# A change to a kernel

A Trainium2 kernel in raw Bass. Each change is traced through the code before it is run; then its result is given, and at the end why.

## The inputs

From the reference program:

~~~python
D_MODEL = 1024
BATCH = 1
SEQ = 512
DEPTH = 2
N_META = 16
NORM_EPS = 1e-6
SSM_D_INNER = 2 * D_MODEL
SSM_HEAD_DIM = 64
SSM_HEADS = SSM_D_INNER // SSM_HEAD_DIM
SSM_GROUPS = 4
SSM_HEADS_PER_GROUP = SSM_HEADS // SSM_GROUPS
SSM_STATE = 128
SSM_CONV = 4
SSM_CHUNK = 256
SSM_CONV_DIM = SSM_D_INNER + 2 * SSM_GROUPS * SSM_STATE
SSM_IN_DIM = SSM_D_INNER + SSM_CONV_DIM + SSM_HEADS
SB_HEAD_DIM = 64
SB_HEADS = D_MODEL // SB_HEAD_DIM
SB_WIDTH = SB_HEADS * SB_HEAD_DIM
SB_Q_BLOCK = 128
D_FF = 256 * ((8 * D_MODEL // 3 + 255) // 256)
FFN_CONV = 3
HEAD_DIM = 64
FOX_HEADS = 8
RET_HEADS = 8
FOX_WIDTH = FOX_HEADS * HEAD_DIM
RET_WIDTH = RET_HEADS * HEAD_DIM
EVEN_MIX_WIDTH = FOX_WIDTH + RET_WIDTH
FOX_Q_BLOCK = 128
RET_CHUNK = 128
EVEN_SIZES = (FOX_WIDTH, FOX_WIDTH, FOX_WIDTH, FOX_HEADS, RET_WIDTH, RET_WIDTH, RET_WIDTH, EVEN_MIX_WIDTH)
EVEN_IN = sum(EVEN_SIZES)
EVEN_SPLITS = tuple(int(v) for v in np.cumsum(EVEN_SIZES)[:-1])
NSA_HEADS = 16
def setup_inputs(seed=0):
    out = dict(first_inputs(seed))
    for name, value in second_inputs(seed + 1).items():
        if name != "x":
            out[name + "_2"] = value
    return out
def setup_inputs(seed=0):
    import zlib
    import numpy as np
    out = dict(_drawn_inputs(seed))
    spreads = {}
    factors = {'kv_norm': 4.857,
     'sb_norm': 8.0,
     'ffn_norm': 2.926,
     'ffn_conv_b': 2.876,
     'even_b_f_2': 42.352,
     'even_gn_g_2': 2.894,
     'odd_norm_g_2': 3.478,
     'odd_b_gate_2': 7.019,
     'odd_pe_k_2': 8.0,
     'odd_pe_v_2': 3.523}
    for name, (base, spread) in spreads.items():
        noise = np.random.default_rng([zlib.crc32(name.encode()), seed]).standard_normal(out[name].shape)
        drawn = base * np.exp(spread * noise) if base else spread * noise
        out[name] = jnp.asarray(drawn.astype(out[name].dtype))
    for name, factor in factors.items():
        out[name] = (out[name] * factor).astype(out[name].dtype)
    return out
~~~

## The kernel

This version passes the check below. Parts that the changes do not touch are left out, as marked.

~~~python
from contextlib import ExitStack
import numpy as np
import concourse.bass as bass
from concourse import mybir
F32 = mybir.dt.float32
ACT = mybir.ActivationFunctionType
ALU = mybir.AluOpType
AX = mybir.AxisListType
P = 128
D = 1024
KD = D // P
META = 16
S = 512
L = META + S
LH = L // 2
SKIP = META - 2
L1 = L - SKIP
BANK = 512
# ... lines 19 to 21 left out
GROUPS = 4
# ... lines 23 to 31 left out
FOXH = 8
RETH = 8
# ... lines 34 to 37 left out
R = 4
SLOT = 2048
PIECES = 4
DK = FT // 2
FIRST = 3
WEIGHT_GAIN = {"sbv": "kv_norm", "sbk": "kv_norm", "sbq": "sb_norm"}
# ... lines 44 to 63 left out
def ssd_order():
    def projections(g):
        return [("B", g, 0), ("C", g, 0)] + [("x", g, j) for j in range(4)]
    def through(g, tiles):
        out = [("carry", g, 0)]
        then = [("z", g + 1, 0), ("bt", g + 1, 0)] if g + 1 < GROUPS else []
# ... lines 70 to 88 left out
        last = g == GROUPS - 1
# ... lines 90 to 119 left out
STREAM = [("ssd", len(SSD_UNITS)), ("ffn0a", 11), ("down0a", 8), ("ffn0b", 11), ("down0b", 8),
# ... lines 121 to 123 left out
          ("ev_z", 4), ("eout", 4),
          ("od_q", 4), ("od_kc", 1), ("od_vc", 1), ("od_ks", 1), ("od_kw", 1), ("od_vs", 1),
          ("od_vw", 1), ("od_z", 4), ("ck", 2), ("cv", 2), ("oout", 4)]
TILES = [("ssd", len(SSD_M)), ("ffn0a", 22), ("down0a", 8), ("ffn0b", 22), ("down0b", 8),
# ... lines 128 to 134 stand in the diff
SBU = 3 * SBH // 2
SBW = 1360
TOP = 17.0
# ... lines 138 to 144 stand in the diff
ODD_TILES = [[(0, 3, 0)], [(0, 2, 0), (0, 0, 384)], [(1, 3, 0)], [(1, 2, 0), (1, 0, 384)], [(0, 1, 0), (1, 1, 256)]]
def bases(pairs):
# ... lines 147 to 154 left out
H0 = {}
# ... lines 156 to 169 left out
def build(nc, x_in, stream, down, params_in, tables_in, out):
    ctx = ExitStack()
    with ctx:
        def sb(name, shape):
            return ctx.enter_context(nc.sbuf_tensor(name, shape, F32))
# ... lines 175 to 182 left out
        def sem(name):
            if name not in sems:
                sems[name] = ctx.enter_context(nc.semaphore(name))
            return sems[name]
# ... lines 187 to 189 left out
        uT, uT_at = sb_at("uT", [P, KD, L])
        sq = sb("sq", [P, 2, L])
        sd = sb("sd", [P, L])
        rstd = sd
        ARENA = 30864
        HS = 2
# ... lines 196 to 201 left out
        PC = ctx.enter_context(nc.psum_tensor("PC", [P, 2, BANK], F32))
        PD = ctx.enter_context(nc.psum_tensor("PD", [P, 2, BANK], F32))
# ... lines 204 to 229 left out
        def r32(ap, first=None):
            for at, cols, t in rounded[ap.tensor.name]:
                if at == first or first is None and at <= ap.offset < at + cols:
                    return bass.AP(tensor=t, offset=ap.offset - at if at else ap.offset,
                                   ap=((cols, P),) + tuple(ap.ap)[1:])
# ... lines 235 to 237 left out
        uhs = uh[:, :, 0:S]
# ... lines 239 to 242 left out
        def raw_slot(n):
            return ring[:, n % HS, :]
        def rest_slot(n):
            return ring[:, HS + n % HS, :]
        def high_slot(n):
            return arena[:, HRING + n % HS * SLOT:HRING + (n % HS + 1) * SLOT]
# ... lines 249 to 258 left out
        ident, ones = prm("ident"), prm("ones")
# ... lines 260 to 274 left out
        raw_ready = [sem(f"raw_ready{r}") for r in range(HS)]
# ... lines 276 to 302 left out
        def signal(eng, *what):
            eng.drain()
            for s in what:
                eng.sem_inc(s, 1)
# ... lines 307 to 319 left out
        ssd = carve([("Xs", 2, 4, L), ("YH", 4, L), ("Zs", 4, L), ("Bs", L), ("Cs", 2, L), ("acs", L), ("pick", 32),
                     ("dtT", 5, 32), ("acsT", 5, 32), ("w2", 5, 32), ("dC", 5, 32),
                     ("Btok", 5, P), ("Gm", 4, P), ("Gm0", 16), ("S", 4, 512), ("Dm", 2, 512), ("L0", HPG, 16),
                     ("raw", CONV - 1 + L), ("cv", 2, L), ("ea", 1), ("xdt", 5, 512), ("xw2", 4, 512),
                     ("GA", L)])
# ... lines 325 to 329 left out
        sums = PC[:, :, :].rearrange("p a b -> p (a b)")[:, V0:V0 + L]
# ... lines 331 to 355 left out
        def sb_out(j):
            return PD[:, :, :].rearrange("p a b -> p (a b)")[:, 2 * BANK - L:2 * BANK]
        vT = arena[:, sbm["W"].offset:sbm["W"].offset + KD * L].rearrange("p (k l) -> p k l", k=KD)
# ... lines 359 to 365 stand in the diff
            kind, _, part = MIX[n]
            ret = kind == "ret"
            tiles = ([(0, 0)], [(1, 0), (3, 384)], [(2, 0)]) if ret else ([(3, 0)], [(2, 0), (0, 384)], [(1, 0)])
            return [(a, at, S - P * a if ret else P * (a + 1)) for a, at in tiles[part]]
        def mix_x_of(n):
            return ev["X"][:, sum(mix_before(n)) % 4, :, :]
        def mix_s(n, e):
            return PS[n % 2][:, e * BANK:(e + 1) * BANK]
        od = carve([("q", 8, S), ("z", 8, S), ("A2", 2, NG, 16, CB + 2), ("ksd", NG, S), ("kwd", NG, S), ("vs", 4, 256), ("vw", 4, 256),
                    ("gates", 48, 4), ("cmp_bias", NH, P), ("h1", 2, P), ("h1v", 2, NG, 4, CB), ("kcmp", P),
                    ("hb", 4), ("mxc", 16), ("rsc", 16), ("cfc", 16), ("cg", NH, 4), ("nm", 4, 4), ("rs", 4, 4),
                    ("gap", 60), ("Vbd", NG, 256), ("PT", 2, 2, S), ("PTc", S)])
# ... lines 378 to 400 left out
        uv = uT[:, :, 0:S]
# ... lines 402 to 414 left out
        def _(sp):
            def load_stage(stage, n, first_unit=0):
# ... lines 417 to 420 left out
                def load(it, r, first):
# ... lines 422 to 429 left out
                    else:
# ... lines 431 to 442 left out
                        elif n_ >= R:
                            sp.wait_ge(ps_full, used_up(U0[stage] + r - R))
# ... lines 445 to 447 left out
                if stage == "ssd":
                    load(0, 1, True)
                    sp.dma_start(par[:, PAR_A:], params_in[:, PAR_A:]).then_inc(sem("loaded_b"), 16)
# ... lines 451 to 465 left out
            sp.dma_start(par[:, 0:PAR_A], params_in[:, 0:PAR_A]).then_inc(loaded, 16)
            sp.dma_start(raw_slot(0), stream[0:1, :, :].rearrange("a p n -> (a p) n")).then_inc(raw_ready[0], 16)
            for k in range(0, KD, 2):
# ... lines 469 to 484 stand in the diff
                    for which, (raw, moved) in enumerate((("kc", 1), ("vc", 1), ("ks", 0), ("kw", 0))):
                        sp.wait_ge(sem("odk_full"), 2 * which + 2)
                        for gg in range(NG):
                            src = odr[raw][DH * (gg % 2):DH * (gg % 2) + DH, gg // 2, :]
                            if moved:
                                dst = od["A2"][:, which, gg, :, :].rearrange("p j c -> p (j c)")
                                w = CB + 2
                                sp.dma_start(dst[0:DH, :], src).then_inc(sem("dup"), 16)
                                sp.dma_start(dst[DH:P, 0:15 * w], src[:, w:16 * w]).then_inc(sem("dup"), 16)
                                sp.dma_start(dst[DH:P, 15 * w:15 * w + CB], src[:, 1:1 + CB]).then_inc(sem("dup"), 16)
                            else:
                                dst = od["ksd" if raw == "ks" else "kwd"][:, gg, :]
                                sp.dma_start(dst[0:DH, :], src).then_inc(sem("dup"), 16)
                                sp.dma_start(dst[DH:P, :], src).then_inc(sem("dup"), 16)
                if stage == "od_z":
                    sp.wait_ge(sem("dup"), 16 * 10 * NG)
# ... lines 501 to 503 left out
            for k in range(0, KD, 2):
                sp.wait_ge(sem("out_full"), k + 2)
                sp.dma_start(out.rearrange("p (k l) -> p k l", k=KD)[:, k:k + 2, :], uv[:, k:k + 2, :]).then_inc(stored, 16)
            sp.wait_ge(stored, 16 * KD // 2)
        @block.tensor
        def _(pe):
# ... lines 510 to 534 left out
            def project(stage, it, per, j, r, k_n, mcol, moving, high=None, ready=None, within=None, tile=None):
                if tile is None:
                    tile = ssd_tile(j) if stage == "ssd" else tile_of(stage, j)
                width = moving.shape[2]
                v0 = first_column(width)
                cut = lambda w: w[:, 0:k_n * (DK * P if k_n == DK else SLOT) // k_n].rearrange("p (k m) -> p k m", k=k_n)
                w = cut(rest_slot(H0[stage] + r) if high is not None else ring[:, slot_of(stage, r), :])
                for k in range(k_n):
                    if within and k == k_n - 1:
                        within()
                    if ready:
                        pe.wait_ge(ready[0], (ready[1][k] if isinstance(ready[1], list) else ready[1] + k) + 1)
                    for a, b in pieces(width):
                        out_, first, last_ = tile[:, v0 + a:v0 + b], k == 0, k == k_n - 1
                        if high is None:
                            last = mm(out_, w[:, k, mcol:mcol + P], moving[:, k, a:b], start=first, stop=last_)
                        else:
                            wh = cut(high_slot(H0[stage] + r))
                            last = three(out_, w[:, k, mcol:mcol + P], wh[:, k, mcol:mcol + P], moving[:, k, a:b],
                                         high[:, k, a:b], first, last_)
                return last
            def unit_ready(stage, it, r):
                if stage in RUN_OF:
                    done, value = rest_done(H0[stage] + r)
                    pe.wait_ge(done, it * R + value)
                else:
                    pe.wait_ge(w_ready[slot_of(stage, r)], 16 * it + 16 * (nth_plain(stage, r) // R + 1))
            def project_units(stage, units, moving, high=None, ready=None, within=None):
                first = units[0] if isinstance(units, range) else 0
                for r in units if isinstance(units, range) else range(units):
                    unit_ready(stage, 0, r)
                    for m in range(2):
                        acquire(pe, stage, 0, 2 * R, 2 * r + m)
                        new = r == first and m == 0
                        project(stage, 0, 2 * R, 2 * r + m, r, KD, m * P, moving, high, ready if new else None,
                                within if new else None).then_inc(ps_full, 1)
# ... lines 571 to 775 left out
            def sb_sums(u):
                def add(e, a, w, rhs):
# ... lines 778 to 818 left out
            project_units("wo", 4, ol[:, :, SKIP:], oh[:, :, SKIP:], (sem("oT_full"), 0))
# ... lines 820 to 827 left out
            for x in "fr":
                project_units(f"ev_q{x}", 2, uv, uhs, (u_full, U_BASE["even"]) if x == "f" else None,
                              (lambda: stats("even", S, True)) if x == "f" else None)
                project_units(f"ev_k{x}", 2, uv, uhs)
# ... lines 832 to 855 stand in the diff
                    for e in range(2):
                        rows = slice(DH * e, DH * e + DH)
                        q, k = ev["q"][rows, tile, :], ev["k"][rows, tile, :]
                        st, mv = (k[:, a * P:(a + 1) * P], q[:, a * P:S]) if ret else (q[:, a * P:(a + 1) * P], k[:, 0:w])
                        last = mm(mix_s(n, e)[:, at:at + w], st, mv, start=m == 0, stop=True, skip_group_check=m > 0)
                if not ret:
                    for e in range(2):
                        for a, at, w in mix_parts(n):
                            last = mm(mix_s(n, e)[:, at + w - P:at + w], ident_b[:, :], hidden_b[:, :], start=False,
                                      stop=True, skip_group_check=True)
                last.then_inc(sem("mix_s"), 1)
# ... lines 867 to 876 left out
            def fox_outputs(n):
# ... lines 878 to 881 left out
                if part == 0 and t:
                    pe.wait_ge(sem("y_raw"), 2 * t - 1)
# ... lines 884 to 890 left out
                if part == 2:
                    last.then_inc(sem("fo_full"), 1)
            def ret_outputs(n):
                _, t, part = MIX[n]
                pe.wait_ge(sem("rt_x"), mix_before(n)[1] + 1)
                if part == 0 and t:
                    pe.wait_ge(sem("gl_full"), t)
                for i, at, w in mix_parts(n):
                    for e in range(2):
                        last = mm(PD[DH * e:DH * e + DH, 1, i * P:S], ev["vr"][:, i, (2 * t + e) * DH:(2 * t + e + 1) * DH],
                                  mix_x_of(n)[:, e, at:at + w], start=part == 0, stop=True, skip_group_check=True)
                if part == 2:
                    last.then_inc(sem("ro_full"), 1)
# ... lines 904 to 915 stand in the diff
                        ret_outputs(n)
                    elif MIX[n][0] == "fox":
                        fox_transposes(n)
                if n + 3 < len(MIX):
# ... lines 920 to 929 stand in the diff
            pe.wait_ge(sem("wf_full"), 2)
# ... lines 931 to 943 left out
            for which, stage in enumerate(("ck", "cv")):
                for hid in range(2):
# ... lines 946 to 949 left out
                    for l2 in range(16):
# ... lines 951 to 958 stand in the diff
                    last = mm(PC[:, 0, 0:P], prm("wk2").rearrange("p (a m) -> p a m", a=2)[:, hid, :], od["h1"][:, hid, :],
# ... lines 960 to 962 left out
                pe.wait_ge(sem("zs_full"), 15)
# ... lines 964 to 968 left out
            def odd_scores(n):
                kind, t, u = ODD[n]
# ... lines 971 to 1010 left out
            def odd_outputs(n):
# ... lines 1012 to 1014 left out
                if n == 0:
                    pe.wait_ge(sem("od_full"), 5)
                    pe.wait_ge(sem("zs_full"), 16)
# ... lines 1018 to 1021 left out
                for branch, a, at, w in odd_tiles(n):
                    for b in range(a + 1):
                        for e in range(2):
                            last = mm(PD[DH * e:DH * e + DH, t % 2, a * P:(a + 1) * P],
                                      od["vw" if branch else "vs"][:, b, g * DH:(g + 1) * DH],
                                      od["PT"][:, f % 2, e, at + b * P:at + (b + 1) * P],
                                      start=u == 0 and t % 2 == 0 and b == 0, stop=True,
# ... lines 1029 to 1043 stand in the diff
                if n < len(ODD):
                    odd_transposes(n)
# ... lines 1046 to 1051 left out
            project_units("oout", 4, yl, yh, (sem("y_full"), 8))
            stats("last", S)
        @block.scalar
        def _(act):
            A = nc.scalar.activation
            act.wait_ge(loaded, 16)
            def hand_over(name, h, k, high=None):
                width = h.shape[2]
                act.wait_ge(h_upd, H_BASE[name] + k + 1)
                if high is not None:
                    A(r32(high[:, k, 0:width]), h[:, k, :], ACT.Copy, scale=gain_of(name, k)).then_inc(sem("uh_full"), 1)
# ... lines 1063 to 1096 left out
            def high_part(stage, it, r):
# ... lines 1098 to 1103 left out
                act.wait_ge(raw_ready[h % HS], it * (R // HS) * 16 + 16 * (h // HS + 1))
                if real in WEIGHT_GAIN:
                    for k in range(KD):
                        cols = slice(256 * k, 256 * k + 256)
                        last = A(r32(high_slot(h)[:, cols]), raw_slot(h)[:, cols], ACT.Copy,
                                 scale=prm(WEIGHT_GAIN[real])[:, k:k + 1])
                    last.then_inc(sem("high_full"), 1)
                else:
                    A(r32(high_slot(h)[:, 0:width]), raw_slot(h)[:, 0:width], ACT.Copy).then_inc(sem("high_full"), 1)
            def high_first(stage):
                for r in range(HS):
# ... lines 1115 to 1120 stand in the diff
                    high_next(stage, 0, r)
                    if each:
# ... lines 1123 to 1125 left out
            for k in range(KD):
                if k % 2 == 0:
                    act.wait_ge(sem(f"x_in{k // 2}"), 16)
                A(r32(uh[:, k, :]), hT[:, k, :], ACT.Copy, scale=prm("ssd_norm")[:, k:k + 1]).then_inc(sem("uh0_full"), 1)
                if k >= 2:
                    act.wait_ge(sem("sum_seen"), k - 1)
                A(sq[:, k % 2, :], hT[:, k, :], ACT.Square).then_inc(sem("square_full"), 1)
# ... lines 1133 to 1287 left out
            def silu_z(stage, z, base, n=8):
                for j in range(n):
                    act.wait_ge(sem("zs_full"), base + j + 1)
# ... lines 1291 to 1306 stand in the diff
                        for m, (a, at, w) in enumerate(mix_parts(n)):
                            x = mix_x_of(n)[:, e, at:at + w]
                            c = 2 * e + m
                            A(x, x, ACT.Exp, bias=ev["nm"][:, f % 4, c:c + 1], scale=-1.0,
                              accum_out=ev["rs"][:, f % 4, c:c + 1])
                        signal(act, sem("fx_e"))
            def fox_copy(n):
# ... lines 1314 to 1316 left out
                A(ev["PT"][:, f % 2, 1, 0:used], PC[:, 1, 0:used], ACT.Copy).then_inc(sem("fx_c1"), 1)
# ... lines 1318 to 1343 stand in the diff
            act.wait_ge(sem("g_full"), 1)
# ... lines 1345 to 1351 left out
            for which, stage in enumerate(("ck", "cv")):
                for hid in range(2):
# ... lines 1354 to 1361 left out
                    else:
                        A(od["h1v"][:, hid, 0, :, :], t[:, 0:CB].unsqueeze(1).to_broadcast([P, 4, CB]), ACT.Silu, bias=b_)
                        for g in range(1, NG):
# ... lines 1365 to 1374 stand in the diff
            nc.scalar.preload_act_table_set("natural_log_exp_and_others")
            def odd_exp(n):
# ... lines 1377 to 1382 left out
                for e in range(2):
                    for m, (_, _, at, w) in enumerate(odd_tiles(n)):
# ... lines 1385 to 1397 stand in the diff
                    return
                act.wait_ge(sem("ns_t"), 2 * f + 2)
# ... lines 1400 to 1406 stand in the diff
            for i in range(4):
                rows = slice(CB * i, CB * (i + 1))
                A(od["Vbd"][rows, :, i * DH:(i + 1) * DH], PD[rows, 0, 0:256].rearrange("p (g d) -> p g d", g=NG), ACT.Copy)
# ... lines 1410 to 1412 left out
            for n in range(len(ODD) + 3):
# ... lines 1414 to 1417 left out
                if n >= 3 and ODD[n - 3][0] == "pair" and ODD[n - 3][2] == 4:
                    t = ODD[n - 3][1]
                    act.wait_ge(sem("ny_raw"), t + 1)
                    A(r32(yh[:, t, :], 0), sq[:, t % 2, 0:S], ACT.Copy).then_inc(sem("ny_high"), 1)
# ... lines 1422 to 1426 left out
        def _(dve):
# ... lines 1428 to 1476 left out
            def scaled(stage, n, dst, width, scale=None, done=None, each=None, then=None, at=0):
                v0 = first_column(width)
                for j in range(n):
                    tile_wait(dve, stage, 0, 2, j)
                    t = tile_of(stage, j)[:, v0:v0 + width]
                    if scale is None:
                        V.tensor_tensor(dst[:, j, 0:width], t, rstd[:, 0:width], ALU.mult).then_inc(free_of(stage, j), 1)
                    else:
                        V.scalar_tensor_tensor(dst[:, j, 0:width], t, scale, rstd[:, at:at + width], ALU.mult, ALU.mult
                                               ).then_inc(free_of(stage, j), 1)
                    if each:
                        signal(dve, each)
                    if then:
                        then(j)
                if done:
                    signal(dve, done)
# ... lines 1493 to 1687 left out
            def gained_rest(n):
                stage, r = gained[n]
                dve.wait_ge(sem("high_full"), H0[stage] + r + 1)
                rest, raw, top = (slot(H0[stage] + r) for slot in (rest_slot, raw_slot, high_slot))
                for k in range(KD):
                    cut = slice(256 * k, 256 * k + 256)
# ... lines 1694 to 1711 left out
            def ffn_dve(i):
# ... lines 1713 to 1735 left out
                def scale(r, m):
# ... lines 1737 to 1791 left out
            scaled("sbq", 8, sbm["qT"][:, :, SKIP:], L1, DH ** -0.5, sem("qkv_full"),
                   then=lambda j: gained_rest(10 + j // 2) if j in (1, 3) else None, at=SKIP)
# ... lines 1794 to 1796 left out
                    V.tensor_scalar(sbm["A"][:, e, sb_zone(u)], sb_z(u, e), TOP, None, ALU.min).then_inc(sem("z_top"), 1)
# ... lines 1798 to 1800 left out
                    V.tensor_tensor(sbm["SP"][:, e, sb_zone(u)], sb_z(u, e), sbm["A"][:, e, sb_zone(u)], ALU.max
                                    ).then_inc(sem("sp_full2"), 1)
# ... lines 1803 to 1838 left out
            V.tensor_tensor_scan(ev["negc"][0:FOXH, :], fone, fl, 0.0, ALU.mult, ALU.add)
            signal(dve, sem("negc_full"))
            evacuate_v("ev_vf", 2, ev["vf"], done=sem("ev_full"))
            scaled("ev_qr", 4, ev["q"][:, 4:8, :], S, done=sem("ev_full"))
            scaled("ev_kr", 4, ev["k"][:, 4:8, :], S, done=sem("ev_full"))
# ... lines 1844 to 1846 left out
            def centred(t):
# ... lines 1848 to 1851 left out
                V.scalar_tensor_tensor(v3, total.unsqueeze(2).to_broadcast([P, RETH, DH]), -1.0 / DH, v3,
                                       ALU.mult, ALU.add).then_inc(sem("ev_full"), 1)
            def residual_stream(k):
                if k < 4:
# ... lines 1856 to 1867 stand in the diff
                    if part == 0:
                        dve.wait_ge(sem("decay_in"), 16 * (t + 1))
                    for i, at, w in mix_parts(n):
                        last = V.tensor_tensor(mix_x_of(n)[:, :, at:at + w],
                                               PS[n % 2].rearrange("p (e c) -> p e c", e=2)[:, :, at:at + w],
                                               ev["decay"][:, :, 0:w], ALU.mult)
# ... lines 1874 to 1885 stand in the diff
                if n >= len(MIX) or MIX[n][0] != "fox":
                    return
                f = mix_before(n)[0]
                r = ev["rs"][:, f % 4, 0:4] if len(mix_parts(n)) == 2 else ev["rs"][:, f % 4, 0:4:2]
                dve.wait_ge(sem("fx_e"), 2 * f + 2)
                V.reciprocal(r, r).then_inc(sem("fx_r"), 1)
# ... lines 1892 to 1896 left out
            def mix_low(c, k):
# ... lines 1898 to 1929 stand in the diff
            for x in ("kc", "vc"):
                V.memset(by_offset(odr[x])[:, :, :, CB:CB + 2], 0.0)
            signal(dve, sem("pad2"))
            scaled("od_q", 8, od["q"], S, DH ** -0.5, sem("od_full"))
# ... lines 1934 to 1952 left out
            def positions():
                dve.wait_ge(sem("dup"), 16 * 10 * NG)
                for which, pe_ in enumerate(("pe_k", "pe_v")):
                    for o in range(2):
                        last = V.tensor_copy(od["A2"][:, which, :, 0:16:2, CB + o],
                                             prm(pe_)[:, 8 * o:8 * o + 8].unsqueeze(1).to_broadcast([P, NG, 8]))
# ... lines 1959 to 1968 stand in the diff
                if n >= 4:
# ... lines 1970 to 2005 left out
            def odd_invert(n):
                if n >= len(ODD) or ODD[n][0] != "pair":
                    return
                f, _ = odd_before(n)
# ... lines 2010 to 2021 stand in the diff
            odd_x(2)
            dve.wait_ge(sem("z_full2"), 2)
            for n in range(len(ODD) + 4):
# ... lines 2025 to 2036 left out
                if n >= 2 and n - 2 < len(ODD) and ODD[n - 2][0] == "pair" and ODD[n - 2][2] == 4:
                    t = ODD[n - 2][1]
                    dve.wait_ge(sem("no_full"), t + 1)
                    V.tensor_tensor(sq[:, t % 2, 0:S], PD[:, t % 2, :], od["z"][:, t, :], ALU.mult).then_inc(sem("ny_raw"), 1)
# ... lines 2041 to 2051 left out
        def _(pool):
            G = nc.gpsimd
            pool.wait_ge(loaded, 16)
            def rest(h, width):
                low, raw, high = (slot(h) for slot in (rest_slot, raw_slot, high_slot))
                for a in range(0, width, width // PIECES):
                    cut = slice(a, a + width // PIECES)
                    last = G.tensor_tensor(r32(low[:, cut]), raw[:, cut], split(high[:, cut]), ALU.subtract)
                last.then_inc(sem("rest_full"), 1)
            def piece(h, n):
                low, raw, high = (slot(h) for slot in (rest_slot, raw_slot, high_slot))
                if n == 0:
                    pool.wait_ge(sem("high_full"), h + 1)
                cut = slice(SLOT // PIECES * n, SLOT // PIECES * (n + 1))
                last = G.tensor_tensor(r32(low[:, cut]), raw[:, cut], split(high[:, cut]), ALU.subtract)
                if n == PIECES - 1:
                    last.then_inc(sem("rest_full"), 1)
            def rests(first, last, skip=0, units=None):
                names = [stage for stage, _ in STREAM if stage in RUN_OF]
                for stage in names[names.index(first):names.index(last) + 1]:
                    if stage in WEIGHT_GAIN:
                        continue
                    width, n = width_of(stage), dict(STREAM)[stage]
                    a = skip if stage == first else 0
                    b = units if units and stage == last else n
                    def body(it, count):
                        for r in range(count):
                            pool.wait_ge(sem("high_full"), it * R + H0[stage] + r + 1)
                            rest(H0[stage] + r, width)
                    if (a, b) == (0, n):
                        steps(pool, n, R, body)
                    else:
                        for r in range(a, b):
                            pool.wait_ge(sem("high_full"), H0[stage] + r + 1)
                            rest(H0[stage] + r, width)
# ... lines 2087 to 2121 left out
            def sb_later(j, e, zone):
                sp_, u_ = sbm["SP"][:, e, :], sbm["U"][:, e, :]
                pool.wait_ge(sem("sp_full2"), 6 * j + 2 * zone + e + 1)
                if zone == 0:
# ... lines 2126 to 2131 left out
                    G.tensor_tensor(u_[:, 272:416], sp_[:, 128:272], u_[:, 0:144], ALU.add).then_inc(sem("later"), 1)
                else:
                    G.tensor_copy(u_[:, 416:544], sp_[:, 432:560])
                    pool.wait_ge(sem("later"), 4 * j + e + 1)
                    G.tensor_tensor(u_[:, 544:816], sp_[:, 560:832], u_[:, 144:416], ALU.add).then_inc(sem("later"), 1)
            for j in range(SBH // 2):
# ... lines 2138 to 2144 stand in the diff
                    for e in range(2):
                        if e == 0:
                            pool.wait_ge(sem("fx_r"), f + 1)
                        for m, (a, at, w) in enumerate(mix_parts(n)):
# ... lines 2149 to 2154 stand in the diff
                            prm("cmp_seen").rearrange("p (a c) -> p a c", a=4)[:, :, 0].unsqueeze(1).to_broadcast([P, NH, 4]),
                            ALU.mult)
# ... lines 2157 to 2163 left out
            for n, (kind, t, u) in enumerate(ODD):
# ... lines 2165 to 2176 left out
                for e in range(2):
                    for m, (b, a, at, w) in enumerate(odd_tiles(n)):
                        x, i = od_x[:, n % 4, e, at:at + w], 2 * e + m
                        last = G.tensor_scalar(x, x, od["rs"][:, n % 4, i:i + 1],
# ... lines 2181 to 2187 stand in the diff
                if 16 <= f < 16 + HS * PIECES:
                    piece(H0["oout"] + (f - 16) // PIECES, (f - 16) % PIECES)
            rests("oout", "oout", skip=HS)
# ... lines 2191 to 2195 left out
def pack(i):
# ... lines 2197 to 2199 left out
    units = []
# ... lines 2201 to 2216 left out
    ev = i["even_w_in_2"][0]
# ... lines 2218 to 2220 left out
    od = i["odd_w_in_2"][0]
# ... lines 2222 to 2306 left out
~~~

## The check

Each version is built for the chip and then run in the instruction-level simulator with its race detector on. The run must end, and the outputs must be finite and agree with the reference within bounds. A version can fail by a data race, a semaphore race, a deadlock, NaN or inf, wrong values, a read of memory that it has not written, or a refusal by the build. The simulator fills memory that was never written with NaN and refuses most reads of bytes that still belong to an earlier tile.

## Change 1, to the kernel above

~~~diff
--- before.py
+++ after.py
@@ -128,7 +128,7 @@
          ("sbv", 8), ("sbk", 8), ("vt", 5), ("sbq", 8), ("wo", 8),
          ("ffn1a", 22), ("down1a", 8), ("ffn1b", 22), ("down1b", 8),
          ("ev_qf", 4), ("ev_kf", 4), ("ev_f", 1), ("ev_vf", 8), ("ev_qr", 4), ("ev_kr", 4), ("ev_vr", 8),
-         ("ev_z", 8), ("eout", 8),
+         ("ev_z", 6), ("eout", 8),
          ("od_q", 8), ("od_g", 1), ("od_kc", 2), ("od_vc", 2), ("od_ks", 2), ("od_kw", 2),
          ("od_vs", 4), ("od_vw", 4), ("od_z", 6), ("ck", 2), ("cv", 2), ("oout", 8)]
 SPLIT_RUNS = [("ssd", "od_z"), ("oout", "oout")]
@@ -138,7 +138,7 @@
 CW = CB + 1
 A2W = 16 * CB + 32
 MIX = [(kind, t, part) for t in range(RETH // 2)
-       for kind, part in (("sums", 0), ("fox", 0), ("ret", 0), ("fox", 1), ("ret", 1), ("ret", 2), ("fox", 2))]
+       for kind, part in (("fox", 0), ("ret", 0), ("fox", 1), ("ret", 1), ("ret", 2), ("fox", 2))]
 ODD = [part for t in range(NH // 2)
        for part in [("pair", t, 0), ("pair", t, 1)] + ([("blocks", t // 2, 0)] if t % 2 == 0 else []) +
        [("pair", t, u) for u in range(2, 5)]]
@@ -359,7 +359,9 @@
         ev = carve([("q", 8, S), ("k", 8, S), ("vf", 4, S), ("vr", 4, S), ("z", 8, S), ("negc", S),
                     ("decay", 2, S), ("go", S), ("gd", S), ("mean", P), ("nm", 4, 4), ("rs", 4, 4), ("X", 4, 2, S),
                     ("PT", 2, 2, S)])
-        mix_sums = uT[:, :, :].rearrange("p k l -> p (k l)")[:, 0:4 * S].rearrange("p (n e c) -> p n e c", n=2, e=2)
+        mix_sums = uT[:, :, :].rearrange("p k l -> p (k l)")[:, 0:8 * S].rearrange("p (h c) -> p h c", h=8)
+        def mix_sums_of(h):
+            return (ev["go"], ev["gd"])[h] if h < 2 else mix_sums[:, h, :]
         def mix_before(n):
             return tuple(sum(kind == of for kind, _, _ in MIX[:n]) for of in ("fox", "ret"))
         def mix_parts(n):
@@ -469,16 +471,27 @@
                 sp.dma_start(hT[:, k:k + 2, :].rearrange("p k l -> p (k l)"), x_in[:, k * L:(k + 2) * L]
                              ).then_inc(sem(f"x_in{k // 2}"), 16)
             for stage, n in STREAM:
-                load_stage(stage, n, 1 if stage in ("ssd", "od_z") else 0)
+                load_stage(stage, 2 if stage == "eout" else n, 1 if stage in ("ssd", "od_z") else 0)
                 if stage in ("ev_z", "eout"):
                     for t in range(0, 1) if stage == "ev_z" else range(1, 4):
                         at = TABLES["decay"][0] + 2 * S * t
+                        if t:
+                            sp.wait_ge(sem("late_z"), 2)
+                            sp.wait_ge(sem("fx_x"), 3 * t - 2)
+                        else:
+                            sp.wait_ge(sem("negc_full"), 1)
+                        for h in (2 * t, 2 * t + 1):
+                            row = ev["negc"][h:h + 1, :]
+                            sp.dma_start(mix_sums_of(h), row.unsqueeze(1).to_broadcast([1, P, S])
+                                         ).then_inc(sem("negc_in"), 16)
                         if t:
                             sp.wait_ge(sem("rt_x"), 3 * t)
                         else:
                             sp.wait_ge(h_upd, H_BASE["even"] + KD)
                         sp.dma_start(ev["decay"].rearrange("p a b -> p (a b)"), tables_in[:, at:at + 2 * S]
                                      ).then_inc(sem("decay_in"), 16)
+                if stage == "eout":
+                    load_stage("eout", 4, 2)
                 if stage == "od_vw":
                     load_stage("od_z", 1)
                     sp.wait_ge(sem("pad2"), 1)
@@ -832,24 +845,20 @@
                 if x == "f":
                     forget("ev_f")
                 tokens_major(f"ev_v{x}", 2, uv, uhs, S)
-            project_units("ev_z", 4, uv, uhs)
+            project_units("ev_z", 3, uv, uhs)
+            def late_gate(stage, m):
+                if m == 0:
+                    unit_ready(stage, 0, 3)
+                project(stage, 0, 2 * R, 6 + m, 3, KD, m * P, uv, uhs, tile=PD[:, m, :]).then_inc(sem("late_z"), 1)
             def mix_scores(n):
                 kind, t, part = MIX[n]
                 if n >= 2:
                     other, t_ = MIX[n - 2][0:2]
                     fox, ret = mix_before(n - 2)
-                    if other == "sums":
-                        pe.wait_ge(sem("nb_full"), 2 * t_ + 2)
-                    elif other == "fox":
+                    if other == "fox":
                         pe.wait_ge(sem("fx_x"), fox + 1)
                     else:
                         pe.wait_ge(sem("rt_x"), ret + 1)
-                if kind == "sums":
-                    for e in range(2):
-                        h = 2 * t + e
-                        mm(mix_s(n, e), ident[0:FOXH, h:h + 1].to_broadcast([FOXH, P]), ev["negc"][0:FOXH, :],
-                           start=True, stop=True).then_inc(sem("nb_ps"), 1)
-                    return
                 ret = kind == "ret"
                 tile = 4 + t if ret else t
                 for m, (a, at, w) in enumerate(mix_parts(n)):
@@ -904,12 +913,15 @@
             def group_mean(t):
                 pe.wait_ge(sem("go_full"), t + 1)
                 mm(PD[:, 1, :], ev["mean"], ev["go"], start=True, stop=True).then_inc(sem("gm_full"), 1)
+            late_gate("ev_z", 0)
             pe.wait_ge(sem("ev_full"), 9)
-            pe.wait_ge(sem("negc_full"), 1)
             for n in range(2):
                 acquire(pe, "eout", 0, 2, n)
-            for n in range(3):
+            for n in range(2):
                 mix_scores(n)
+            late_gate("ev_z", 1)
+            mix_scores(2)
+            pe.wait_ge(sem("zs_full"), 8)
             for n in range(len(MIX) + 1):
                 if n < len(MIX):
                     if MIX[n][0] == "ret":
@@ -920,10 +932,8 @@
                     mix_scores(n + 3)
                 if n and MIX[n - 1][0] == "fox":
                     fox_outputs(n - 1)
-                if n == len(MIX) - 1:
-                    group_mean(n // 7)
-                if n and n % 7 == 0 and n < len(MIX):
-                    group_mean(n // 7 - 1)
+                if n % 6 == 5:
+                    group_mean(n // 6)
             project_units("eout", 4, yl, yh, (sem("y_full"), [2 * k if k < 4 else 2 * k - 7 for k in range(KD)]))
             project_units("od_q", 4, uv, uhs, (u_full, U_BASE["odd"]), lambda: stats("odd", S, True))
             acquire(pe, "od_g", 0, 2, 0)
@@ -951,8 +961,6 @@
                         last = mm(t[:, 0:NG * CW].rearrange("p (g c) -> p g c", g=NG), w[:, l2, :],
                                   od["A2"][:, which, :, 2 * l2 % 16, l2 // 8:l2 // 8 + CW], start=l2 == 0, stop=l2 == 15)
                     last.then_inc(ps_full, 1)
-            def late_gate(m):
-                project("od_z", 0, 2 * R, 6 + m, 3, KD, m * P, uv, uhs, tile=PD[:, m, :]).then_inc(sem("late_z"), 1)
             def compressed():
                 pe.wait_ge(sem("h1_full"), 2)
                 for hid in range(2):
@@ -1029,15 +1037,14 @@
                                       skip_group_check=True)
                 if u == 4:
                     last.then_inc(sem("no_full"), 1)
-            unit_ready("od_z", 0, 3)
-            late_gate(0)
+            late_gate("od_z", 0)
             for n in range(2):
                 acquire(pe, "oout", 0, 2, n)
             pe.wait_ge(sem("od_full"), 3)
             for n in range(2):
                 odd_scores(n)
             compressed()
-            late_gate(1)
+            late_gate("od_z", 1)
             pe.wait_ge(sem("od_full"), 4)
             odd_scores(2)
             for n in range(len(ODD) + 1):
@@ -1115,6 +1122,13 @@
                     high_part(stage, 0, r)
             def high_next(stage, it, r):
                 high_part(stage, it, r + HS)
+            def high_piece(h, n):
+                if n == 0:
+                    act.wait_ge(raw_ready[h % HS], 16 * (h // HS + 1))
+                cut = slice(SLOT // PIECES * n, SLOT // PIECES * (n + 1))
+                last = A(r32(high_slot(h)[:, cut]), raw_slot(h)[:, cut], ACT.Copy)
+                if n == PIECES - 1:
+                    last.then_inc(sem("high_full"), 1)
             def watch(stage, n_tiles, per_unit, each=None):
                 for r in range(n_tiles // per_unit):
                     tile_wait(act, stage, 0, n_tiles, (r + 1) * per_unit - 1)
@@ -1291,16 +1305,14 @@
                     A(z[:, j, :], z[:, j, :], ACT.Silu)
                     if j % 2:
                         high_next(stage, 0, j // 2)
-            silu_z("ev_z", ev["z"], 0)
-            signal(act, sem("z_full2"))
+            def late_silu(z, base, j):
+                act.wait_ge(sem("zs_full"), base + j + 1)
+                A(z[:, j, :], z[:, j, :], ACT.Silu)
+            silu_z("ev_z", ev["z"], 0, 6)
+            late_silu(ev["z"], 0, 6)
             nc.scalar.preload_act_table_set("natural_log_exp_and_others")
             def mix_ahead(n):
-                kind, t, part = MIX[n]
-                if kind == "sums":
-                    for e in range(2):
-                        act.wait_ge(sem("nb_ps"), 2 * t + e + 1)
-                        A(mix_sums[:, t % 2, e, :], mix_s(n, e), ACT.Copy).then_inc(sem("nb_full"), 1)
-                if kind == "fox":
+                if MIX[n][0] == "fox":
                     f = mix_before(n)[0]
                     act.wait_ge(sem("fx_x"), f + 1)
                     for e in range(2):
@@ -1318,26 +1330,31 @@
             def mix_high(c, k):
                 act.wait_ge(sem("y_raw"), c + 1)
                 A(r32(yh[:, k, :], 0), sq[:, c % 2, 0:S], ACT.Copy).then_inc(sem("y_high"), 1)
-            for n in range(3):
-                mix_ahead(n)
+            mix_ahead(0)
+            late_silu(ev["z"], 0, 7)
+            signal(act, sem("z_full2"))
+            nc.scalar.preload_act_table_set("natural_log_exp_and_others")
+            mix_ahead(2)
             for n in range(len(MIX) + 4):
-                t = n // 7
+                t = n // 6
                 if n < len(MIX) and MIX[n][0] == "fox":
                     fox_copy(n)
                 if n + 3 < len(MIX):
                     mix_ahead(n + 3)
-                if n % 7 == 6:
+                if n % 6 == 4 and n < len(MIX):
                     act.wait_ge(sem("gd_full"), t + 1)
                     A(ev["go"], ev["gd"], ACT.Square).then_inc(sem("go_full"), 1)
-                if n and n % 7 == 0:
-                    act.wait_ge(sem("gm_full"), t)
+                if n % 6 == 5:
+                    act.wait_ge(sem("gm_full"), t + 1)
                     A(ev["go"], PD[:, 1, :], ACT.Ln, bias=prm("gn_eps")).then_inc(sem("gl_full"), 1)
-                    act.wait_ge(sem("gl_full"), t)
+                    act.wait_ge(sem("gl_full"), t + 1)
                     A(ev["go"], ev["go"], ACT.Exp, scale=-0.5).then_inc(sem("gr_full"), 1)
-                if n >= 7 and n % 7 == 2:
+                if n >= 6 and n % 6 == 1:
                     mix_high(2 * t - 2, t - 1)
-                if n >= 7 and n % 7 == 3:
+                if n >= 6 and n % 6 == 2:
                     mix_high(2 * t - 1, 3 + t)
+                if 6 <= n < 6 + PIECES:
+                    high_piece(H0["eout"] + 1, n - 6)
             watch("eout", 8, 2, lambda k: hand_over("odd", h2, k, uhs))
             deviation("odd", S, True)
             watch("od_q", 8, 2)
@@ -1365,10 +1382,7 @@
                             A(od["h1v"][:, hid, g, :, :], t[:, CW * g:CW * g + CB].unsqueeze(1).to_broadcast([P, 4, CB]),
                               ACT.Silu, bias=b_)
                     signal(act, free_of(stage, hid), sem("h1_full"))
-            def late_silu(j):
-                act.wait_ge(sem("zs_full"), 8 + j + 1)
-                A(od["z"][:, j, :], od["z"][:, j, :], ACT.Silu)
-            late_silu(6)
+            late_silu(od["z"], 8, 6)
             act.wait_ge(sem("cmp_out"), 1)
             A(od["kcmp"], PC[:, 0, 0:P], ACT.Copy)
             signal(act, sem("od_full"))
@@ -1385,13 +1399,6 @@
                         x, i = od_x[:, n % 4, e, at:at + w], 2 * e + m
                         A(x, x, ACT.Exp, bias=od["nm"][:, n % 4, i:i + 1], scale=-1.0, accum_out=od["rs"][:, n % 4, i:i + 1])
                     signal(act, sem("ns_e"))
-            def high_piece(h, n):
-                if n == 0:
-                    act.wait_ge(raw_ready[h % HS], 16 * (h // HS + 1))
-                cut = slice(SLOT // PIECES * n, SLOT // PIECES * (n + 1))
-                last = A(r32(high_slot(h)[:, cut]), raw_slot(h)[:, cut], ACT.Copy)
-                if n == PIECES - 1:
-                    last.then_inc(sem("high_full"), 1)
             def odd_copy(n):
                 f, c = odd_before(n)
                 if ODD[n][0] == "blocks":
@@ -1400,7 +1407,7 @@
                 A(od["PT"][:, f % 2, 1, :], PC[:, 1, :], ACT.Copy).then_inc(sem("ns_c1"), 1)
             for n in range(2):
                 odd_exp(n)
-            late_silu(7)
+            late_silu(od["z"], 8, 7)
             signal(act, sem("z_full2"))
             act.wait_ge(sem("cmp_out"), 2)
             act.wait_ge(sem("vbd_zero"), 1)
@@ -1856,12 +1863,13 @@
                     centred(k)
                 V.scalar_tensor_tensor(h2[:, k, :], h2[:, k, :], prm("final_norm")[:, k:k + 1], sq[:, 1, 0:S],
                                        ALU.mult, ALU.mult)
-            scaled("ev_z", 8, ev["z"], S, each=sem("zs_full"), then=residual_stream)
-            dve.drain()
+            scaled("ev_z", 6, ev["z"], S, each=sem("zs_full"), then=residual_stream)
+            def late_z(z, of, m):
+                dve.wait_ge(sem("late_z"), of + m + 1)
+                V.tensor_tensor(z[:, 6 + m, :], PD[:, m, :], rstd[:, 0:S], ALU.mult)
+                signal(dve, sem("zs_full"))
             def mix_x(n):
                 kind, t, part = MIX[n]
-                if kind == "sums":
-                    return
                 f, r = mix_before(n)
                 dve.wait_ge(sem("mix_s"), f + r + 1)
                 if kind == "ret":
@@ -1874,12 +1882,12 @@
                     last.then_inc(sem("rt_x"), 1)
                     return
                 if part == 0:
-                    dve.wait_ge(sem("nb_full"), 2 * t + 2)
+                    dve.wait_ge(sem("negc_in"), 32 * (t + 1))
                 for e in range(2):
                     for m, (a, at, w) in enumerate(mix_parts(n)):
                         c = 2 * e + m
                         V.tensor_tensor_reduce(out=mix_x_of(n)[:, e, at:at + w], in0=mix_s(n, e)[:, at:at + w],
-                                               in1=mix_sums[:, t % 2, e, 0:w], scale=-1.0, scalar=3e38, op0=ALU.add,
+                                               in1=mix_sums_of(2 * t + e)[:, 0:w], scale=-1.0, scalar=3e38, op0=ALU.add,
                                                op1=ALU.min, accum_out=ev["nm"][:, f % 4, c:c + 1])
                 signal(dve, sem("fx_x"))
             def mix_invert(n):
@@ -1898,32 +1906,38 @@
                 dve.wait_ge(sem("y_high"), c + 1)
                 V.tensor_tensor(r32(yl[:, k, :], 0), sq[:, c % 2, 0:S], split(yh[:, k, :], 0), ALU.subtract
                                 ).then_inc(sem("y_full"), 1)
-            for n in range(3):
+            late_z(ev["z"], 0, 0)
+            residual_stream(6)
+            for n in range(2):
                 mix_x(n)
-            mix_invert(1)
-            dve.wait_ge(sem("z_full2"), 1)
-            for n in range(len(MIX) + 5):
-                t = n // 7
+            mix_invert(0)
+            late_z(ev["z"], 0, 1)
+            mix_x(2)
+            residual_stream(7)
+            dve.drain()
+            for n in range(len(MIX) + 4):
+                t = n // 6
                 if n < len(MIX) and MIX[n][0] == "fox":
                     fox_copy(n)
+                if n % 6 == 4 and n < len(MIX):
+                    dve.wait_ge(sem("ro_full"), t + 1)
+                    V.tensor_copy(ev["gd"], PD[:, 1, :]).then_inc(sem("gd_full"), 1)
+                if n >= 6 and n % 6 == 1:
+                    dve.wait_ge(sem("z_full2"), 1)
+                    dve.wait_ge(sem("fo_full"), t)
+                    V.tensor_tensor(sq[:, 0, 0:S], PD[:, 0, :], ev["z"][:, t - 1, :], ALU.mult).then_inc(sem("y_raw"), 1)
                 if n + 3 < len(MIX):
                     mix_x(n + 3)
                 mix_invert(n + 2)
-                if n % 7 == 5 and t < RETH // 2:
-                    dve.wait_ge(sem("ro_full"), t + 1)
-                    V.tensor_copy(ev["gd"], PD[:, 1, :]).then_inc(sem("gd_full"), 1)
-                if n >= 7 and n % 7 == 1:
-                    dve.wait_ge(sem("fo_full"), t)
-                    V.tensor_tensor(sq[:, 0, 0:S], PD[:, 0, :], ev["z"][:, t - 1, :], ALU.mult).then_inc(sem("y_raw"), 1)
-                if n >= 7 and n % 7 == 2:
+                if n >= 6 and n % 6 == 1:
                     dve.wait_ge(sem("gr_full"), t)
                     y = sq[:, 1, 0:S]
                     V.scalar_tensor_tensor(y, ev["gd"], prm("gn_g")[:, t - 1:t], ev["z"][:, 3 + t, :], ALU.mult, ALU.mult)
                     dve.drain()
                     V.tensor_tensor(y, y, ev["go"], ALU.mult).then_inc(sem("y_raw"), 1)
-                if n >= 7 and n % 7 == 3:
+                if n >= 6 and n % 6 == 2:
                     mix_low(2 * t - 2, t - 1)
-                if n >= 7 and n % 7 == 4:
+                if n >= 6 and n % 6 == 3:
                     mix_low(2 * t - 1, 3 + t)
             residual("eout", "odd", h2, uv, uhs)
             inverse("odd", S, True)
@@ -1959,10 +1973,6 @@
                 last.then_inc(sem("pe_in"), 1)
             scaled("od_z", 6, od["z"], S, each=sem("zs_full"),
                    then=lambda j: positions() if j == 4 else None)
-            def late_z(m):
-                dve.wait_ge(sem("late_z"), m + 1)
-                V.tensor_tensor(od["z"][:, 6 + m, :], PD[:, m, :], rstd[:, 0:S], ALU.mult)
-                signal(dve, sem("zs_full"))
             def odd_x(n):
                 kind, t, u = ODD[n]
                 dve.wait_ge(sem("ns_s"), n + 1)
@@ -2010,12 +2020,12 @@
                 r = od["rs"][:, n % 4, 0:4] if len(odd_tiles(n)) == 2 else od["rs"][:, n % 4, 0:4:2]
                 dve.wait_ge(sem("ns_e"), 2 * f + 2)
                 V.reciprocal(r, r).then_inc(sem("ns_r"), 1)
-            late_z(0)
+            late_z(od["z"], 2, 0)
             for n in range(2):
                 odd_x(n)
             for n in range(2):
                 odd_invert(n)
-            late_z(1)
+            late_z(od["z"], 2, 1)
             V.memset(od["Vbd"][:, :, :], 0.0)
             signal(dve, sem("vbd_zero"))
             dve.wait_ge(sem("loaded_b"), 32)
@@ -2138,7 +2148,7 @@
                 for zone in range(2):
                     for e in range(2):
                         sb_later(j, e, zone)
-            rests("wo", "eout", skip=HS, units=HS)
+            rests("wo", "eout", skip=HS, units=1)
             for n in range(len(MIX)):
                 if MIX[n][0] == "fox":
                     f = mix_before(n)[0]
@@ -2149,6 +2159,8 @@
                             x, c = mix_x_of(n)[:, e, at:at + w], 2 * e + m
                             last = G.tensor_scalar(x, x, ev["rs"][:, f % 4, c:c + 1], prm("ones")[:, 0:1], ALU.mult, ALU.mult)
                         last.then_inc(sem("fx_p"), 1)
+                if 10 <= n < 10 + PIECES:
+                    piece(H0["eout"] + 1, n - 10)
             rests("eout", "od_z", skip=HS)
             pool.wait_ge(sem("gates_full"), 1)
             G.tensor_tensor(od["cg"], od["gates"].rearrange("p (h b) a -> p h b a", b=3)[:, :, 0, :],
@@ -2181,7 +2193,7 @@
                                                od["gates"][:, 6 * t + 3 * e + 1 + b, a:a + 1], ALU.mult, ALU.mult)
                     last.then_inc(sem(f"ns_p{e}"), 1)
                 if (t, u) == (0, 1):
-                    pool.wait_ge(sem("late_z"), 2)
+                    pool.wait_ge(sem("late_z"), 4)
                     odd_tables(1)
                 if u == 0 and 1 <= t < NH // 2 - 1:
                     odd_tables(t + 1)
~~~

### Trace

1. The diff, hunk by hunk.
- TILES: ev_z goes from 8 tiles to 6, while STREAM keeps 4 units.
- MIX: "sums" is dropped, leaving 6 entries per t and 24 in all.
- mix_sums: now 8*S columns of uT; heads 0 and 1 live in ev["go"] and ev["gd"].
- SP: eout loads are split 2 + 2; broadcast DMAs of negc rows increment negc_in.
- PE: late_gate is generalised to take the stage, still with PD banks 0/1 and sem late_z; the sums matmuls and the negc_full wait go; group_mean moves.
- ACT: high_piece moves up, late_silu is generalised, the loop has period 6, and eout unit 1 is split in pieces.
- DVE: late_z is generalised, mix_x reads mix_sums_of, the loop is reordered.
- Pool: rests stops at one eout unit, piece runs at n=10..13, and the late_z wait becomes 4.

2. Space and index. uT is [P, 8, 528] = 4224 columns, and 8*512 = 4096 fits. Heads run 2t, 2t+1 to 7, and negc has FOXH = 8 rows. Heads 2..7 occupy columns 1024..4095.

3. Does the negc DMA overwrite uT while the gate still reads uv? For t≥1 SP has `sp.wait_ge(sem("late_z"), 2)`. The second late_z is on the last matmul of late_gate("ev_z",1), the last printed reader of uv in this stage. The Trainium skill's TensorE page says matmuls complete in program order, so all earlier reads are finished.

4. Can one negc_in value be met by other DMAs' increments? Two DMAs per t share the semaphore. The t=1 pair waits `fx_x` ≥ 1, signalled by mix_x(0) after `negc_in` ≥ 32. The t=2 pair waits fx_x ≥ 4, which is mix_x(6), after ≥ 64; t=3 waits 7, mix_x(12), after ≥ 96. At most one pair is in flight before its wait passes. No ambiguity.

5. Is the broadcast DMA legal? The source is `[1, P, S]` with step 0 over P, the destination `[P, S]`. The skill's DMA page permits a repeating source, and the destination names each element once. The slowest non-unit dims are 128 on both sides. The ranks differ, unlike the other printed DMAs; element counts agree (65536). Nothing printed refuses it.

6. go and gd at t=0: does a later write reach them before the last fox read? Parts 0, 1, 2 are n=0, 2, 5. mix_x(5) runs in DVE iteration 2 and ends in `signal(dve, ...)`, a drain. The gd copy is iteration 4; ACT's Square into go waits gd_full. Earlier use of those arena bytes: the DMA waits negc_full, signalled after ev_f's scan. The scratch of `centred` (`total`) is in left-out lines, so no verdict rests there.

7. PD banks. late_gate(0) writes PD[:,0], late_gate(1) PD[:,1]. The DVE reads each after late_z 1 and 2. The first fox_outputs or ret_outputs follows `pe.wait_ge(sem("zs_full"), 8)`: 6 from scaled plus 2 from late_z. Both reads are over.

8. Start-up cycle? PE: gate 0, acquire, scores 0, 1, gate 1, scores 2 (fx_x 1), zs_full 8. DVE: late_z 0, mix_x(0) (mix_s 1, negc_in 32), mix_x(1) (decay_in 16), mix_invert(0) (fx_e 2), late_z 1. ACT: zs 7, mix_ahead(0) giving fx_e 2, then zs 8. SP's t=0 DMAs need only negc_full and h_upd. Everything advances; ACT's mix_ahead(2) is fed by mix_x(2), which follows late_z 1.

9. Middle trips. PE n=4: ret_outputs(4) gives ro_full 1. DVE n=4 copies gd. ACT n=4 squares. PE n=5: transposes(5), scores(8) (fx_x of mix_x(6), DVE n=3), group_mean(0). ACT n=5: fox_copy(5), mix_ahead(8), Ln, gl_full 1. PE n=7: ret_outputs(7) takes gl_full 1, and fox_outputs(6) needs y_raw 1. DVE n=7 issues that right after z_full2 1 and fo_full 1 (PE n=6), before mix_x(10). No cycle.

10. X slots: is X[n%4] overwritten early? DVE iteration n writes the slot of n-1. mix_x(n+3) waits mix_s n+4; PE issues those scores after its transposes or outputs of n-1, so completion implies those reads finished. PS[n%2] is guarded by fx_x or rt_x of n-2.

11. sq and gd reuse. sq[:,0] is written at 7 and 13; mix_low(0) reads at 8 after y_high. gd is read at 7 and rewritten at 10. residual_stream(7) reads sq[:,1] before the loop's first write at 7.

12. Weight ring. silu_z makes high_next at j=1, 3, 5: ev_z units 2, 3 and eout 0. eout 1 comes from high_piece at ACT n=6..9; its slot was ev_z unit 3's, and ACT had already seen zs_full 8 by then. Pool: units=1 does eout 0; piece(0) at n=10 waits high_full for unit 1. Could Pool starve ACT there? ACT n≤9 needs transposes of fox 6 and 8, served by Pool before n=10. rests then resumes at 2. rest_full and high_full remain consecutive.

13. SP: eout units 2 and 3 now load after the t=3 DMAs. With the old order, unit 3 would sit behind unit 1's late rest; now the decay and negc DMAs come first. Waits rt_x 3, 6, 9 and fx_x 1, 4, 7 are met by DVE without those loads. The internals of load and used_up are left out; od_z, with 6 tiles for 4 units, already goes through load.

14. Last trip. PE n=23 runs group_mean(3), n=24 fox_outputs(23). DVE n=25 forms both y, mix_low at 26 and 27 (range 28). ACT mix_high at 25, 26; the n%6==4 branches are guarded by n < 24. y_full reaches 8.

15. Removed waits: negc_full on PE served only the sums; nb_full is replaced by negc_in; z_full2 moves to just before z's first read at n=7. Odd counts: late_z 3, 4, Pool 4, zs_full base 8. PE increments late_z twice in each stage, so these agree. The z write and Silu are drained by signal.

16. Weighing: no fault follows from the printed lines. The riskiest access is the negc broadcast into uT and go/gd, closed by `sp.wait_ge(sem("late_z"), 2)` and `dve.wait_ge(sem("negc_in"), 32 * (t + 1))`. What remains open is the unseen scratch of `centred` and the DMA's rank mismatch. The forecast is a pass.

Verdict before the run: it passes the check (chance of passing: 77 in 100).

### Result

The version passed the check. It also gave the right result on a Trainium2 chip.

## Why change 1 passed

A near version failed with a semaphore race:

~~~text
SemaphoreRace: SP (I-394) increments semaphore 126:negc_in from 32 to 48 and is not ordered after DVE (I-22276)'s wait for it >= 32, which can be met by SP (I-385) (incremented it to 16), SP (I-386) (incremented it to 32) and also by SP (I-386) (incremented it to 32) and this update: on hardware the wait may pass after either.
~~~

From that version to this one (the hunks that bear on the fault; 2 others are left out):

~~~diff
--- before.py
+++ after.py
@@ -474,14 +474,15 @@
                 load_stage(stage, 2 if stage == "eout" else n, 1 if stage in ("ssd", "od_z") else 0)
                 if stage in ("ev_z", "eout"):
-                    for h in range(0, 2) if stage == "ev_z" else range(2, FOXH):
-                        if h == 0:
-                            sp.wait_ge(sem("negc_full"), 1)
-                        elif h == 2:
-                            sp.wait_ge(sem("late_z"), 2)
-                        row = ev["negc"][h:h + 1, :]
-                        sp.dma_start(mix_sums_of(h), row.unsqueeze(1).to_broadcast([1, P, S])
-                                     ).then_inc(sem("negc_in"), 16)
                     for t in range(0, 1) if stage == "ev_z" else range(1, 4):
                         at = TABLES["decay"][0] + 2 * S * t
+                        if t:
+                            sp.wait_ge(sem("late_z"), 2)
+                            sp.wait_ge(sem("fx_x"), 3 * t - 2)
+                        else:
+                            sp.wait_ge(sem("negc_full"), 1)
+                        for h in (2 * t, 2 * t + 1):
+                            row = ev["negc"][h:h + 1, :]
+                            sp.dma_start(mix_sums_of(h), row.unsqueeze(1).to_broadcast([1, P, S])
+                                         ).then_inc(sem("negc_in"), 16)
                         if t:
                             sp.wait_ge(sem("rt_x"), 3 * t)
~~~

The riskiest place is the semaphore `negc_in`. Four pairs of broadcast DMAs raise it, and DVE waits on it with `dve.wait_ge(sem("negc_in"), 32 * (t + 1))`. The line that keeps it right is `sp.wait_ge(sem("fx_x"), 3 * t - 2)`. The values 1, 4 and 7 are signalled at the end of `mix_x` for n = 0, 6 and 12, each after DVE has passed 32, 64 and 96. So no later pair starts before the earlier wait has been met.

The near version issued heads 2 to 7 together after `late_z` ≥ 2 alone. That value comes from PE's second gate. PE issues it after `mix_scores(0)` and `mix_scores(1)`, neither of which waits for DVE's `mix_x`. The third DMA could therefore start before DVE had passed its wait for 32. The message names exactly this: SP I-394 takes `negc_in` from 32 to 48, unordered with the wait of DVE I-22276.

The deciding rule comes from the message and from the Trainium skill's DMA page. A DMA's 16 arrives as separate engine completions, so with two DMAs in flight on one semaphore a later one can fill the count before an earlier one has landed. The wrong data this could give on a chip was not run for the near version. The other two hunks are not printed here.

The trace in hindsight. The forecast was right. Step 4 decided it: it asked whether another DMA's increments could meet a `negc_in` wait and closed that with `fx_x` 1, 4 and 7 against 32, 64 and 96, which recount correctly. Step 16 names the broadcast as the riskiest access but quotes only the `late_z` and `negc_in` lines; the near version had that same `late_z` wait and failed, so the `fx_x` line belongs there. The pass settles the doubts about the DMA's differing ranks (step 5) and the scratch of `centred` (step 6) for this build, and the chip run gave the right result too. Steps 12 and 13 rested partly on left-out lines: the slot numbering in `H0`, and `load` and `used_up`.

To carry over. When several DMAs raise one semaphore that another engine waits on at intermediate values, check that each later DMA is issued only after something that the waiting engine signals once its earlier wait has passed, or after the increments which that wait counts have all arrived. A wait on a third engine's progress does not give that order unless that progress itself depends on the waiter having passed or on those increments.
